# A change to a kernel

A Trainium2 kernel in Tile. Each change is traced through the code before it is run; then its result is given, and at the end why.

## The inputs

From the reference program:

~~~python
D_MODEL = 2048
BATCH = 1
SEQ = 256
DEPTH = 1
MEM_LEN = 256
RMS_EPS = 1e-6
MLSTM_HEADS = 4
MLSTM_WIDTH = D_MODEL // 2
MLSTM_V_DIM = MLSTM_WIDTH // MLSTM_HEADS
MLSTM_QK_DIM = MLSTM_V_DIM // 2
MLSTM_QK_WIDTH = MLSTM_HEADS * MLSTM_QK_DIM
MLSTM_CHUNK = 64
GATE_SOFTCAP = 15.0
RWKV_WIDTH = D_MODEL // 2
RWKV_HEAD = 64
RWKV_HEADS = RWKV_WIDTH // RWKV_HEAD
RWKV_DECAY_RANK = 64
RWKV_A_RANK = 64
RWKV_GATE_RANK = 160
RWKV_GN_EPS = 64e-5
MLSTM_COLS = (MLSTM_QK_WIDTH, MLSTM_QK_WIDTH, MLSTM_WIDTH, MLSTM_WIDTH, MLSTM_HEADS, MLSTM_HEADS)
RWKV_COLS = (RWKV_WIDTH, RWKV_WIDTH, RWKV_WIDTH, RWKV_DECAY_RANK, RWKV_A_RANK, RWKV_GATE_RANK)
MLSTM_TOTAL = sum(MLSTM_COLS)
RWKV_TOTAL = sum(RWKV_COLS)
GATE_TOTAL = 2 * D_MODEL
IN_COLS = MLSTM_TOTAL + RWKV_TOTAL + GATE_TOTAL
XATTN_HEADS = 4
XATTN_HEAD_DIM = 128
XATTN_WIDTH = XATTN_HEADS * XATTN_HEAD_DIM
D_FF = 4 * D_MODEL
CONV_WIDTH = 3
kernel_name = "hybrid_mlstm_rwkv7_gated_xattn_convffn"
~~~

The reference program's inputs, by name, type and shape:

~~~text
x: float32 [1, 256, 2048]
mem: float32 [1, 256, 2048]
mix_pre_norm: float32 [1, 2048]
w_in: float32 [1, 2048, 10536]
mlstm_b_i: float32 [1, 4]
mlstm_b_f: float32 [1, 4]
mlstm_head_norm: float32 [1, 1024]
rwkv_mu: float32 [1, 3360]
rwkv_w0: float32 [1, 1024]
rwkv_w_up: float32 [1, 64, 1024]
rwkv_a0: float32 [1, 1024]
rwkv_a_up: float32 [1, 64, 1024]
rwkv_g_up: float32 [1, 160, 1024]
rwkv_k_k: float32 [1, 1024]
rwkv_k_a: float32 [1, 1024]
rwkv_r_k: float32 [1, 16, 64]
rwkv_ln_g: float32 [1, 1024]
rwkv_ln_b: float32 [1, 1024]
w_branch_a: float32 [1, 1024, 2048]
w_branch_b: float32 [1, 1024, 2048]
w_mix_out: float32 [1, 2048, 2048]
mix_post_norm: float32 [1, 2048]
xattn_pre_norm: float32 [1, 2048]
mem_norm: float32 [1, 2048]
xattn_wq: float32 [1, 2048, 512]
xattn_wkv: float32 [1, 2048, 1024]
xattn_wo: float32 [1, 512, 2048]
xattn_post_norm: float32 [1, 2048]
ffn_pre_norm: float32 [1, 2048]
ffn_w_up: float32 [1, 2048, 16384]
ffn_conv_w: float32 [1, 3, 16384]
ffn_conv_b: float32 [1, 16384]
ffn_w_down: float32 [1, 8192, 2048]
ffn_post_norm: float32 [1, 2048]
~~~

## The kernel

This version passes the check below. Parts that the changes do not touch are left out, as marked.

~~~python
import math
from contextlib import ExitStack
import numpy as np
import concourse.bass as bass
import concourse.tile as tile
from concourse import mybir
F32 = mybir.dt.float32
F32R = mybir.dt.float32r
AF = mybir.ActivationFunctionType
ALU = mybir.AluOpType
AX = mybir.AxisListType
P = 128
D = 2048
S = 256
KD = D // P
EPS = 1e-6
GN_EPS = 64e-5
CAP = 15.0
DECAY = -math.exp(-0.5)
DFF = 8192
_COLS = [
    ("mixg", 16), ("xg", 16), ("mg", 16), ("fg", 16), ("hn", 8), ("mu", 27),
# ... lines 23 to 25 left out
PC = {}
# ... lines 27 to 30 left out
NPAR = _o
_CC = [("id", 128), ("sm", 64), ("im", 64), ("bd", 64)]
CC = {}
# ... lines 34 to 37 left out
NCON = _o
class Meter:
    def __init__(self, eng, fixed, per):
        self.eng, self.fixed, self.per, self.spent = eng, fixed, per, 0.0
    def __getattr__(self, name):
        f = getattr(self.eng, name)
        if name == "dma_start":
            return f
        def call(out, *a, **k):
            n = 1
            for w in out.shape[1:]:
                n *= w
            self.spent += self.fixed + self.per * n
            return f(out, *a, **k)
        return call
class Spread:
    RATE_D, RATE_A, CAP = 640.0, 820.0, 1200.0
    def __init__(self, act, dve):
        self.act, self.dve = act, dve
        self.bulk, self.back, self.chains = [], [], []
        self.cd = self.ca = 0.0
        self.tick = 0
    def _piece(self, s):
        d0, a0 = self.dve.spent, self.act.spent
        try:
            next(s["gen"])
        except StopIteration:
            s["done"] = True
        self.cd -= self.dve.spent - d0
        self.ca -= self.act.spent - a0
        if s["done"]:
            for l in (self.bulk, self.back, self.chains):
                if s in l:
                    l.remove(s)
    def add(self, gen, chain=0, phase=0, back=False, ahead_of=None, free=False):
        s = {"gen": gen, "done": False, "gap": chain, "next": self.tick + phase, "free": free}
        if ahead_of in self.back:
            self.back.insert(self.back.index(ahead_of), s)
        else:
            (self.chains if chain else self.back if back else self.bulk).append(s)
        return s
    def half(self):
# ... lines 80 to 82 left out
        for s in self.bulk[:1] + self.back[:2]:
            if self.cd > 0 and self.ca > 0 and not s["done"]:
                had = self.cd, self.ca
                self._piece(s)
# ... lines 87 to 92 left out
    def until(self, s, ready):
        while not ready():
            self._piece(s)
    def patience(self, s, n):
        for _ in range(n):
            if s["done"]:
                break
            yield
        self.need(s)
    def need(self, s):
        while s and not s["done"]:
            if s in self.bulk:
                self._piece(self.bulk[0])
            elif s in self.back:
                self._piece(self.back[0])
            else:
                self._piece(s)
def layer(tc, d, dbg=None):
    with ExitStack() as ctx:
        ctx.enter_context(tc.manual_schedule())
        _layer(ctx, tc, tc.nc, d, dbg or (lambda n, t: None))
def _layer(ctx, tc, nc, d, dbg):
# ... lines 115 to 117 left out
    cp = ctx.enter_context(tc.tile_pool(name="cp", bufs=1))
    wp = ctx.enter_context(tc.tile_pool(name="wp", bufs=4))
    mp = ctx.enter_context(tc.tile_pool(name="mp", bufs=1))
    pp = ctx.enter_context(tc.tile_pool(name="pp", bufs=4, space=bass.MemoryType.PSUM))
    def U(name, shape=None, dt=F32):
        return mp.tile(shape or [P, 8, S], dt, tag="U", bufs=7, name=name)
    def T2(name, shape=None, dt=F32):
        return mp.tile(shape or [P, 2, S], dt, tag="T2", bufs=6, name=name)
    def big(name, shape=None, dt=F32):
        return mp.tile(shape or [P, KD, S], dt, tag="big", bufs=2, name=name)
    def hT(name):
        return mp.tile([P, KD, S], F32R, tag="hT", bufs=2, name=name)
    def C(name, tag, shape=None, dt=F32):
        return mp.tile(shape or [P, S], dt, tag=tag, bufs=1, name=name)
    def small(name, shape, bufs=2):
        return mp.tile(shape, F32, tag="sm_" + name, bufs=bufs, name=name)
    def acc(name, shape=None):
        return pp.tile(shape or [P, 512], F32, tag="acc", bufs=4, name=name)
    def aux(name, shape=None):
        return pp.tile(shape or [P, 512], F32, tag="aux", bufs=4, name=name)
    def mm(out, lhsT, rhs, start=True, stop=True):
        pe.matmul(out, lhsT, rhs, start=start, stop=stop, skip_group_check=True)
    def keep_warm(n):
        q = aux("warm", [P, P])
        for _ in range(n):
            mm(q, ones.broadcast_to((P, P)), ones.broadcast_to((P, P)))
    x0 = [U("x0"), U("x1")]
    xq = [x0[c // 4][:, c % 4 * 2:c % 4 * 2 + 2] for c in range(8)]
    par = cp.tile([P, NPAR], F32, name="par")
    act.dma_start(par[:, 0:16], d["par"][:, 0:16])
    con = cp.tile([P, NCON], F32, name="con")
    up = C("up", "bg0", [P, 1024])
    def pcol(n, i=0, w=1):
        return par[:, PC[n] + i:PC[n] + i + w]
    def ccol(n, w, o=0):
        return con[:, CC[n] + o:CC[n] + o + w]
    ident = ccol("id", 128)
    E2 = [slice(0, 64), slice(64, 128)]
    mhalf = cp.tile([P, 16], F32, name="mhalf")
# ... lines 157 to 159 left out
    ones = cp.tile([P, 1], F32, name="ones")
    pool.memset(ones, 1.0)
    bones = cp.tile([P, P], F32R, name="bones")
# ... lines 163 to 167 left out
    seg = C("seg", "m1")
    pool.memset(seg, 1.0)
    pool.memset(seg[:, 0:S:64], 0.0)
    om = cp.tile([P, 27], F32, name="om")
    oka = cp.tile([P, 8], F32, name="oka")
    def rstd_of(out, ss, n, eps=EPS):
        v = small("var", [P, 8])[:, 0:out.shape[1]]
        dve.tensor_scalar(v, ss, 1.0 / n, eps, op0=ALU.mult, op1=ALU.add)
        pool.tensor_tensor(out, v, mhalf[:, 0:out.shape[1]], op=ALU.pow)
    def tables(name):
        nc.scalar.preload_act_table_set(name)
        act.spent += 1280.0
    def split(hi, lo, src):
        act.copy(hi, src)
        dve.tensor_sub(lo, src, hi)
    def split_gain(hi, lo, src, g):
        act.activation(hi, src, AF.Identity, scale=g)
        dve.scalar_tensor_tensor(lo, src, g, hi, op0=ALU.mult, op1=ALU.subtract)
    def bc(ap, n):
        return ap.unsqueeze(1).broadcast_to((ap.shape[0], n, ap.shape[1]))
    class Stat:
        def __init__(self, name, tag="ysb1", sq="au"):
            self.name, self.tag, self.sq = name, tag, sq
            self.rc = cp.tile([P, 2], F32, name=name + "_c")
            self.n = 0
            self.done = False
        def start(self):
            self.acc = C(self.name, self.tag, [P, 2, S])
        def square(self):
            return C("sq", f"{self.sq}{self.n % 2}", [P, 2, S])
        def add(self, src):
            if self.n == 0:
                self.start()
                act.activation(self.acc, src, AF.Square)
            else:
                q = self.square()
                act.activation(q, src, AF.Square)
                dve.tensor_add(self.acc, self.acc, q)
            self.n += 1
        def fold(self):
            dve.tensor_add(self.acc[:, 0], self.acc[:, 0], self.acc[:, 1])
        def ones_of(self, vs, start=False, stop=False):
            if start:
                self.q = aux("stb", [P, S])
            for i, v in enumerate(vs):
                mm(self.q, ones.broadcast_to((P, P)), v, start=start and i == 0, stop=stop and i + 1 == len(vs))
        def last(self):
            self.rb = cp.tile([P, S], F32, tag="strb", bufs=1, name=self.name + "_b")
            act.activation(self.rb, self.q, AF.Ln, scale=1.0 / D, bias=epsc)
            act.activation(self.rb, self.rb, AF.Exp, scale=-0.5)
            self.done = True
        def column(self):
            q = aux("st", [P, 2])
            for t in range(2):
                mm(q[:, t:t + 1], self.acc[:, 0, t * P:(t + 1) * P], ones, start=(t == 0))
            rstd_of(self.rc, q, D)
            self.done = True
        def row(self):
            q = aux("stb", [P, S])
            for t in range(2):
                mm(q[:, t * P:(t + 1) * P], self.rc[:, t:t + 1].broadcast_to((P, P)), ident)
            return q
        def column_of_sums(self, n=1):
            self.fold()
            for _ in range(n):
                yield
            self.column()
            self.done = False
            for _ in range(n):
                yield
            self.done = True
        def early_column(self):
            self.fold()
            for _ in range(5):
                yield
            self.column()
        def finish(self, n=2):
            yield from self.column_of_sums(n)
            self.rb = cp.tile([P, S], F32, tag="strb", bufs=1, name=self.name + "_b")
            dve.tensor_copy(self.rb, self.row())
            yield
    blocks = []
    def block(kind, srcs, xs, evac, before=None, cols=512, pool_=None, pre=None, bankwise=False, tail=0):
        blocks.append(dict(kind=kind, srcs=srcs, xs=xs, evac=evac, before=before, cols=cols,
                           pool=pool_ or acc, pre=pre, task=None, bankwise=bankwise, tail=tail))
        return blocks[-1]
    KICK = {16: 0, 26: 1, 32: 0, 52: 1, 60: 0, 104: 0, 108: 0, 111: 0, 116: 0, 117: 1, 120: 1, 134: 0, 140: 0, 144: 1,
            159: 1, 168: 0, 215: 0, 218: 1, 235: 0, 242: 0, 256: 0, 280: 1}
    class Feed:
        def __init__(self, order):
            self.kind = [k for k, s in order]
            self.src = [s for k, s in order]
            self.raw, self.st, self.nd, self.ns, self.nl = {}, {}, 0, 0, 0
            self.sm = [big(f"w0{i}", [P, 4, 2, 512]) for i in range(2)]
        def begin(self):
            r = self.raw[0] = self.sm[0][:, 0]
            for j in range(2):
                sp.dma_start(xq[0][:, j], d["x"][:, j])
                act.dma_start(r[:, j], self.src[0][:, j])
            act.dma_start(par[:, 16:NPAR], d["par"][:, 16:NPAR])
            act.activation(mhalf[:, 0:1], mhalf[:, 0:1], AF.Copy)
            self.nd = 1
        def dma(self, upto):
            while self.nd <= min(upto, len(self.src) - 1):
                s = self.src[self.nd]
                if self.nd < 8:
                    r = self.sm[self.nd // 4][:, self.nd % 4]
                else:
                    r = wp.tile(list(s.shape), F32, tag="raw", bufs=4, name="raw")
                sp.dma_start(r, s)
                self.raw[self.nd] = r
                self.nd += 1
        def staged(self, name, r, i):
            k, c = r.shape[1:]
            kick = KICK.get(i)
            e = -(-c // 64) * 64
            o = 0 if c >= 512 and self.kind[i] == "tm" else 16
            if kick is not None:
                o, e = (24, e + 24) if kick == 0 else (o, e + 8)
            w = wp.tile([P, 1024 + 128], F32R, tag=name, bufs=4, name=name)
            return w[:, o:o + k * e].rearrange("p (k c) -> p k c", k=k)[:, :, 0:c]
        def hi(self, upto):
            while self.ns <= min(upto, len(self.src) - 1):
                self.dma(self.ns)
                r = self.raw[self.ns]
                wh = self.staged("wh", r, self.ns)
                nc.scalar.copy(wh, r)
                self.st[self.ns] = [wh, None]
                self.ns += 1
        def first(self):
            r, wh, wl = self.raw.pop(0), self.staged("wh", self.src[0], 0), self.staged("wl", self.src[0], 0)
            nc.vector.tensor_copy(wh[:, 0], r[:, 0])
            for kj in range(2):
                x_split(0, kj)
                if kj:
                    nc.scalar.copy(wh[:, 1], r[:, 1])
                nc.vector.tensor_sub(wl[:, kj], r[:, kj], wh[:, kj])
            self.st[0] = [wh, wl]
            self.ns = self.nl = 1
        def lo(self, upto):
            self.hi(upto)
            while self.nl <= min(upto, len(self.src) - 1):
                r = self.raw.pop(self.nl)
                wl = self.staged("wl", r, self.nl)
                nc.vector.tensor_sub(wl, r, self.st[self.nl][0])
                self.st[self.nl][1] = wl
                self.nl += 1
    def halves(banks, wx, first, last, g):
        wh, wl, xh, xl = wx
        c = slice(g * S, (g + 1) * S)
        for t in range(2):
            o, r = banks[g][:, t], slice(t * P, t * P + P)
            mm(o, xh[:, r], wh[:, c], start=(first and t == 0), stop=False)
            mm(o, xl[:, r], wh[:, c], start=False, stop=False)
            mm(o, xh[:, r], wl[:, c], start=False, stop=last)
    def tm_products(o, t, c, wx, first, last):
        wh, wl, xh, xl = wx
        t = slice(t // P * P, t // P * P + P)
        c = slice(c, c + o.shape[1])
        mm(o, xh[:, t], wh[:, c], start=first, stop=False)
        mm(o, xl[:, t], wh[:, c], start=False, stop=False)
        mm(o, xh[:, t], wl[:, c], start=False, stop=last)
    def visits():
        out = []
        for b in blocks:
# ... lines 333 to 337 left out
            elif b is entry[0]:
                out += [(v, c, c + 1) for c in range(n) for v in entry]
            elif b is not entry[1]:
                out.append((b, 0, n))
        return out
    def run():
# ... lines 344 to 351 left out
        for b, c0, c1 in order:
            if c0 == 0:
                if len(pend) >= 2 and b["pool"] is acc:
                    side.need(pend[-2])
                if b["before"]:
# ... lines 357 to 359 left out
                for _ in range(n):
                    if b["pool"] is acc:
                        if len(ring) >= 4:
                            side.need(ring[-4]["task"])
# ... lines 364 to 366 left out
                if b["bankwise"]:
                    b["apart"] = aux("fm", [P, S])
            banks, nm, k = b["banks"], b["cols"] // P, b["k"]
            nk = sum(s.shape[1] for s in b["srcs"])
# ... lines 371 to 375 left out
            for ci, s in enumerate(srcs):
# ... lines 377 to 383 left out
                feed.dma(i + 6)
                wh, wl = feed.st.pop(i)
                for kj in range(s.shape[1]):
                    xh, xl = b["xs"](k) if kj else ahead
                    first, last = k == 0, k == nk - 1
                    if b["kind"] == "fm":
                        steps = []
                        for m in range(nm):
                            o = banks[m // 2][:, m % 2]
                            a, c = wh[:, kj, m * P:(m + 1) * P], wl[:, kj, m * P:(m + 1) * P]
                            steps.append([(o, a, xh, first and m % 2 == 0, False), (o, c, xh, False, last),
                                          (o, a, xl, False, False)])
                        if first and entry and b is entry[0]:
# ... lines 397 to 404 left out
                    elif b is xv:
                        for g in range(2):
                            halves(banks, (wh[:, kj], wl[:, kj], xh, xl), first, last, g)
                    else:
                        for g, o in enumerate(banks):
                            n = o.shape[1]
                            tm_products(o, g * P * n // b["cols"], g * n % b["cols"], (wh[:, kj], wl[:, kj], xh, xl),
                                        first, last)
                            if len(banks) == 4 and g == 1:
                                side.half()
# ... lines 415 to 419 left out
            if nt:
# ... lines 421 to 423 left out
                for s in tail:
                    w = feed.st.pop(i)
                    for kj in range(s.shape[1]):
                        steps.append((w[0][:, kj], w[1][:, kj]) + tuple(ahead[len(steps)]))
# ... lines 428 to 430 left out
                for g, o in enumerate(banks):
# ... lines 432 to 440 left out
                    else:
# ... lines 442 to 444 left out
                        for ti, (si, m) in enumerate(turns):
# ... lines 446 to 448 left out
                            c = slice((g * 2 + m) * P, (g * 2 + m + 1) * P)
                            q = b["apart"] if g and m else o[:, m]
                            mm(q, wh[:, c], xh, start=ti == 0 or (bool(g and m) and si == 0), stop=False)
                            mm(q, wh[:, c], xl, start=False, stop=False)
# ... lines 453 to 467 left out
    def W(name, blk):
        return [d[name][blk, c] for c in range(d[name].shape[1])]
    hh, hl = hT("hh"), hT("hl")
    xs0 = lambda k: (hh[:, k], hl[:, k])
    st0 = Stat("st0")
    def x_split(c, j):
        split_gain(hh[:, c * 2 + j], hl[:, c * 2 + j], xq[c][:, j], pcol("mixg", c * 2 + j))
    def x_piece(c):
        for j in range(2):
            x_split(c, j)
    def x_load(c):
        sp.dma_start(xq[c], d["x"][:, c * 2:c * 2 + 2])
# ... lines 480 to 493 left out
    def pre_sm(ci, feed):
        if ci == 0:
            sp.dma_start(up[0:64], d["w_up"])
        if ci == 1:
            sp.dma_start(up[64:128], d["a_up"])
    M, tasks = {}, {}
    flip = [0]
    def PR():
        flip[0] += 1
        if flip[0] % 2:
            M["pr"] = C("pr", "bg1", [P, 2, 2, S])
        return M["pr"][:, 1 - flip[0] % 2]
    def shiftmix(out, pr, mi, rows=slice(0, P)):
        act.activation(out[rows], pr[rows], AF.Copy, scale=om[rows, mi:mi + 1])
        dve.scalar_tensor_tensor(out[rows, 1:S], pr[rows, 0:S - 1], pcol("mu", mi)[rows], out[rows, 1:S],
                                 op0=ALU.mult, op1=ALU.add)
    def statistic():
        dve.tensor_scalar(om, pcol("mu", 0, 27), -1.0, 1.0, op0=ALU.mult, op1=ALU.add)
        dve.tensor_scalar(oka, pcol("ka", 0, 8), -1.0, 1.0, op0=ALU.mult, op1=ALU.add)
        for c in (6, 7):
            st0.add(xq[c])
            yield
        yield from st0.finish(3)
    def sm_evac(ps):
        s1, s2 = T2("smw"), C("smr", "mt1", [P, 2, 96])
        pool.memset(s2, 0.0)
        for t in range(2):
# ... lines 521 to 524 left out
        for _ in range(3):
# ... lines 526 to 530 left out
        for t in range(2):
            pe.transpose(p2[0:96, t * P:(t + 1) * P], s2[:, t], ident)
        wa, gl = C("wa", "m0"), T2("gl")
        gl0, gl1 = gl[:, 0], gl[:, 1]
        shiftmix(wa, pr[:, 0], 24)
# ... lines 536 to 538 left out
        R = [T2("rows") for _ in range(4)]
# ... lines 540 to 543 left out
        act.activation(wa[0:64], wa[0:64], AF.Tanh)
        tasks["smr"] = side.add(sm_rest(wa, gl0, gl1), back=True)
        yield
    def sm_rest(wa, gl0, gl1):
# ... lines 548 to 560 left out
        for _ in range(4):
# ... lines 562 to 580 left out
    cols = cp.tile([P, 8, 4], F32, name="cols")
    enm = cp.tile([P, 2, 4], F32, name="enm")
    IS, YQ, YF = 6, 2, 2
    CI = {(0, 0): 0, (0, 1): 1, (0, 2): 2, (0, 3): 3, (1, 2): 4, (1, 3): 5}
    id4 = cp.tile([4, 4], F32R, name="id4")
    def gates():
        act.copy(id4, con[0:4, 0:4])
        RT = M["rows"]
        R = [RT[i // 2][0:4, i % 2] for i in range(8)]
# ... lines 590 to 634 left out
        for _ in range(4):
# ... lines 636 to 648 left out
        for _ in range(4):
# ... lines 650 to 671 left out
    pce = cp.tile([P, 8, 4], F32, name="pce")
    def r_evac(hf):
        def gen(ps):
            if hf == 0:
                yield from statistic()
                M["rr"] = U("rr")
            for g in range(2):
                pr = PR()
                dve.tensor_mul(pr, ps[g], bc(st0.rb, 2))
                yield
                for j in range(2):
                    p = hf * 4 + g * 2 + j
                    shiftmix(M["rr"][:, p], pr[:, j], p)
                yield
# ... lines 686 to 707 left out
        KR, BK, at, lw, rr = M["KR"], M["BK"], M["at"], M["lw"], M["rr"]
# ... lines 709 to 754 left out
    def head_sums(name, v):
        h, l = T2("hsh", dt=F32R), T2("hsl", dt=F32R)
        yield
        split(h, l, v)
        for _ in range(4):
            yield
        q = aux(name, [P, 2, S])
        for j in range(2):
            mm(q[:, j], bones, h[:, j], stop=False)
            mm(q[:, j], bones, l[:, j], start=False)
        return q
    def inverses():
        yield from side.patience(tasks["k"], 60)
        KR, BK = M["KR"], M["BK"]
        flat = lambda v: v.rearrange("p a b -> p (a b)")
        L = C("L", "au0", [P, 32, 32])
# ... lines 771 to 786 left out
        A = C("A", "au1", [P, 32, 32])
# ... lines 788 to 807 left out
    def start_rwkv():
        if M.get("inv") and ("v", 0) in M and ("v", 1) in M and "r" not in tasks:
            tasks["r"] = side.add(rwkv(), chain=GAP, phase=4)
# ... lines 811 to 835 left out
    def bonus(hf):
        yield from side.patience(tasks["k"], 60)
        M["bv"] = M["vT"]
        for g in range(2):
            p0 = hf * 4 + g * 2
            q = yield from head_sums("bon", M["rr"][:, p0:p0 + 2])
            dve.tensor_mul(M["bv"][:, p0:p0 + 2], q, M["vT"][:, p0:p0 + 2])
            yield
    T = [cp.tile([P, 4, 64], F32, name=f"T{hf}") for hf in range(2)]
    GAP = 3
    def rwkv():
# ... lines 847 to 850 left out
        H = range(2)
# ... lines 852 to 856 left out
        au = [C("au", f"au{hf}", [P, 2, 2, 4, 64]) for hf in H]
# ... lines 858 to 862 left out
        def gram(c, hf):
            qs = [aux("gram", [P, 4, 128]) for _ in H]
            for j in range(4):
                for e in H:
                    mm(qs[e][:, j], flat(BK[E2[e], hf * 4 + j, c]), flat(KR[E2[e], hf * 4 + j, c]))
            def evac():
                for e in H:
                    dve.tensor_mul(ab[hf][:, e], qs[e][:, :, 0:64], bc(sm, 4))
                    dve.tensor_mul(gr[hf][c % 2][:, e], qs[e][:, :, 64:128], bc(im, 4))
            return evac
        def turn(q, c, hf, js):
            for j in js:
                pe.transpose(q[:, j - js[0]], flat(BK[:, hf * 4 + j, c]), ident)
        def inverse(c, hf, k):
            return cmt[:, k, :, hf * 16 + c * 4:hf * 16 + c * 4 + 4].rearrange("p s j -> p j s")
        def diagonal(c):
            for hf in H:
                dve.tensor_copy(m0[:, hf], inverse(c, hf, 0))
        def transposed(c):
            for hf in H:
                dve.tensor_mul(mt[hf].rearrange("p j (b s) -> p j b s", b=2),
                               inverse(c, hf, 1).unsqueeze(2).broadcast_to((P, 4, 2, 32)), bd)
        def values(c):
            for hf in H:
                v = vt[E2[c % 2], c // 2, hf * 512:(hf + 1) * 512].rearrange("p (j e v) -> p e j v", j=4, e=2)
                for e in H:
                    act.copy(uv[hf][E2[1 - e], e], v[:, e])
        def carried(c):
            for hf in H:
                for e in H:
                    act.copy(ab[hf][E2[e], e], KR[E2[e], hf * 4:hf * 4 + 4, c, 0])
                    act.copy(uv[hf][E2[e], e], T[hf][E2[e]])
        def quarter(name, c, js, more):
            q = aux(name, [P, 512])
            if more:
                turn(q[:, 256:512].rearrange("p (j t) -> p j t", j=2), c, 1, js)
            return q, q[:, 0:256].rearrange("p (h j s) -> p h j s", h=2, j=4)
        def level1(q, v, more):
            for hf, j, e in heads:
                mm(v[quart[1][e], hf, j], ab[hf][quart[0][e], e, j, 32:64], m0[quart[0][e], hf, j])
            def evac():
                act.copy(m1[quart[1][0]], v[quart[1][0]])
                dve.tensor_copy(m1[quart[1][1]], v[quart[1][1]])
                if more:
                    act.copy(flat(bkt[1][:, 0:2]), q[:, 256:512])
            return evac
# ... lines 909 to 915 left out
        yield
        level1(*quarter("lv1", 0, (0, 1), True), True)()
        yield
        for c in range(4):
# ... lines 920 to 945 left out
            if c == 2:
                yield from turned(0, ysb_done)
                yield
            q = aux("U", [P, 2, 4, 64])
# ... lines 950 to 1000 left out
            if c % 2:
                ysb_done = ysb
                yield from norm(ysb, [gr[hf][1].rearrange("p e j t -> p (e j) t") for hf in H])
        yield from turned(1, ysb)
        tasks["hb"] = side.add(hb_split(), back=True)
    def norm(ysb, sqs):
        for hf, y in enumerate(ysb):
# ... lines 1008 to 1036 left out
    def q_evac(i):
        def gen(ps):
            if i == 0:
                yield from side.patience(tasks["k"], 12)
                M["qk"] = U("qk")
            qk = M["qk"]
            for g in range(2):
                o = qk[:, i * 4 + g * 2:i * 4 + g * 2 + 2]
                if i == 0:
                    dve.tensor_mul(o, ps[g], bc(st0.rb, 2))
                else:
                    dve.scalar_tensor_tensor(o, ps[g], 128 ** -0.5, bc(st0.rb, 2), op0=ALU.mult, op1=ALU.mult)
                yield
            if i == 1:
# ... lines 1051 to 1061 left out
    def vm_evac(n):
        def gen(ps):
            if n == 0:
                M["vm"] = U("vm", [P, 2, 1024])
            for t in range(2):
                act.activation(M["vm"][:, t, n * 512:(n + 1) * 512], ps[t], AF.Copy, scale=st0.rc[:, t:t + 1])
            yield
        return gen
    def o_evac(n):
        def gen(ps):
            if n == 0:
                side.need(tasks["bon", 1])
                M["so"] = U("so", [P, 2, 1024])
            for t in range(2):
                act.activation(M["so"][:, t, n * 512:(n + 1) * 512], ps[t], AF.Sigmoid, scale=st0.rc[:, t:t + 1])
            yield
            if n == 1:
                tasks["ml"] = side.add(mlstm(), chain=6)
        return gen
    def need_ha():
        side.need(o1["task"])
        side.need(tasks["ml"])
    def mlstm():
        pw, vm, so = M["pw"], M["vm"], M["so"]
        M["pws"] = T2("pws")
        dve.tensor_add(M["pws"].rearrange("p a b -> p (a b)").rearrange("p (h q) -> p h q", h=4),
                        pw[:, :, 128:256], pw[:, :, 256:384])
        for t in range(2):
# ... lines 1090 to 1107 left out
            for h in range(4):
                if h % 2 == 0:
                    jk = T2("jk")
                act.activation(jk[:, h % 2], qn[h // 2][:, h % 2], AF.Square, scale=rd[:, h:h + 1],
                               accum_out=ssh[:, h:h + 1])
# ... lines 1113 to 1131 left out
    def hb_split():
        need_ha()
        gl0, gl1 = M["gl"]
        gup = [C("gup", f"au{i}", [P, 2, 512]) for i in range(2)]
        for i, w in enumerate(gup):
            sp.dma_start(w[:, 0], d["g_up"][0:128, i * 512:i * 512 + 512])
            sp.dma_start(w[0:32, 1], d["g_up"][128:160, i * 512:i * 512 + 512])
        hb = [U(f"hb{i}", dt=F32R) for i in range(2)]
        M["hb"] = hb
        gs, g3 = T2("gs", dt=F32R), C("g3", "m0", dt=F32R)
        split(gs[:, 0], gs[:, 1], gl0)
        act.copy(g3[0:32], gl1[0:32])
# ... lines 1144 to 1170 left out
    def gate_evac(i, cb):
        def gen(ps):
            sg = [T2("sg") for _ in range(2)]
            M["sg", i, cb] = sg
            for g in range(2):
                dve.tensor_mul(sg[g], ps[g], bc(st0.rb, 2))
                act.activation(sg[g], sg[g], AF.Sigmoid)
                yield
        return gen
# ... lines 1180 to 1190 left out
                    dve.tensor_mul(pa, ps[g], sg[g])
                else:
                    dve.tensor_mul(sg[g], ps[g], sg[g])
                    dve.tensor_add(sg[g], sg[g], pa)
                    split(M["mg"][0][:, s2], M["mg"][1][:, s2], sg[g])
                yield
        return gen
    def y_evac(b, st, key, gname):
        def gen(ps):
            if b == 0:
                M[key] = [U("z0"), U("z1")]
            z = M[key][b // 2]
            def carry(g, js=(0, 1), src=None):
                for j in js:
                    m = (b % 2) * 4 + g * 2 + j
                    act.activation(z[:, m], ps[g][:, j] if src is None else src, AF.Copy, scale=pcol(gname, b * 4 + g * 2 + j))
            for g in range(2):
                st.add(ps[g])
                carry(g)
                yield
            if b == 3:
                yield from st.column_of_sums()
        return gen
    def y_last(b, st, key, gname):
        def carry(src, m):
            act.activation(M[key][b // 2][:, (b % 2) * 4 + m], src, AF.Copy, scale=pcol(gname, b * 4 + m))
        def after(ps):
            st.add(ps[0])
            st.fold()
        def mid(ps):
            M["sql"] = C("sql", "bg0", [P, 2, S])
            act.activation(M["sql"][:, 0], ps[1][:, 0], AF.Square)
            for j in range(2):
                carry(ps[0][:, j], j)
            st.ones_of((st.acc[:, 0], M["sql"][:, 0]), start=True)
        def gen(ps):
            end = xo3["apart"]
            act.activation(M["sql"][:, 1], end, AF.Square)
            st.ones_of((M["sql"][:, 1],), stop=True)
            carry(ps[1][:, 0], 2)
            st.last()
            yield
            carry(end, 3)
            yield
        return after, mid, gen
    def part(v, k2):
        return v[k2 // 4][:, (k2 % 4) * 2:(k2 % 4) * 2 + 2]
    class Residual:
        def __init__(self, st, key, st2, hi, lo, gname, early):
            self.a = (st, key, hi, lo, gname)
            self.early, self.stats = early, None
            self.st2, self.ready = st2, 0
            self.task = side.add(self.run(), chain=2 if early else 0)
        def run(self):
            st, key, hi, lo, gname = self.a
            z, xr = M[key], M["xr"]
            for _ in range(10):
                if st.done:
                    break
                yield
            while not st.done:
                side._piece(side.bulk[0])
            if self.early:
                rb = st.row()
            else:
                rb = st.rb
                keep_warm(5)
            def parts(i, js=(0, 1)):
                for j in js:
                    k = i * 2 + j
                    act.activation(hi[:, k], part(xr, i)[:, j], AF.Identity, scale=pcol(gname, k))
                for j in js:
                    k = i * 2 + j
                    dve.scalar_tensor_tensor(lo[:, k], part(xr, i)[:, j], pcol(gname, k), hi[:, k],
                                             op0=ALU.mult, op1=ALU.subtract)
                self.ready = i + 1
            def scale(i):
                dve.tensor_mul(part(z, i), part(z, i), bc(rb, 2))
            def add(i):
                dve.tensor_add(part(xr, i), part(xr, i), part(z, i))
            if self.early:
                yield
            a, x = part(z, 0), part(xr, 0)
            for j in range(2):
                dve.tensor_mul(a[:, j], a[:, j], rb)
                dve.tensor_add(x[:, j], x[:, j], a[:, j])
            if self.early:
                scale(1)
                parts(0)
# ... lines 1280 to 1283 left out
            for i in range(1, 8):
                if i == 1:
                    add(1)
                if i < 7:
                    scale(i + 1)
                    add(i + 1)
                parts(i)
                if i == 1 and not self.early:
                    side.more()
                if self.early:
                    self.st2.add(part(xr, i - 1))
                    if i == 7:
                        self.st2.add(part(xr, 7))
                        self.stats = side.add(self.st2.early_column(), chain=1, free=True)
                elif i == 6:
                    self.stats = side.add(self.squares(), chain=1)
                yield
        def squares(self):
            for i in range(8):
                self.st2.add(part(M["xr"], i))
                yield
            for _ in range(2):
                yield
            yield from self.st2.finish(2)
        def wait(self, n):
            for _ in range(n):
                if self.stats and self.stats["done"]:
                    break
                yield
            side.need(self.task)
            side.need(self.stats)
        def tile(self, k):
            n = min(k // 2 + (3 if self.early else 2), 8)
            side.until(self.task, lambda: self.ready >= n)
            return self.a[2][:, k], self.a[3][:, k]
    block("fm", W("w_in", 0), xs0, r_evac(0), pre=pre_r0)
    block("tm", [d["w_sm"][c] for c in range(8)], xs0, sm_evac, cols=296, pre=pre_sm)
    block("fm", W("w_in", 1), xs0, r_evac(1))
    for hf in range(2):
        block("fm", W("w_in", 2 + hf), xs0, k_evac(hf))
    for hf in range(2):
        block("fm", W("w_in", 4 + hf), xs0, v_evac(hf))
    def drain_bulk():
        while side.bulk:
            side._piece(side.bulk[0])
    block("fm", W("w_in", 6), xs0, q_evac(0))
    block("fm", W("w_in", 7), xs0, q_evac(1), )
    for n in range(2):
        block("tm", W("w_in", 8 + n), xs0, vm_evac(n))
    for n in range(2):
        o1 = block("tm", W("w_in", 10 + n), xs0, o_evac(n))
    def need_hb():
        side.need(tasks["r"])
        side.need(tasks["hb"])
    sty = Stat("sty")
    stm = Stat("stm", "ysb0")
    def mem_prep():
        M["mh"], M["ml"] = hT("mh"), hT("ml")
        ts = []
        for c in range(10):
            if c % 2 == 0 and c < 8:
                ts.append(C("mem", f"bg{c // 2 % 2}", [P, 4, S]))
                sp.dma_start(ts[c // 2], d["mem"][:, c * 2:c * 2 + 4])
            if c >= 2:
                t = ts[c // 2 - 1][:, c % 2 * 2:c % 2 * 2 + 2]
                for j in range(2):
                    k = c * 2 - 4 + j
                    split_gain(M["mh"][:, k], M["ml"][:, k], t[:, j], pcol("mg", k))
                stm.add(t)
            yield
        yield from stm.finish()
    def start_mem():
        tasks["mem"] = side.add(mem_prep(), chain=3)
    def gated(i, cb, before):
        xs = lambda k: (M[("ha", "hb")[i]][0][:, k], M[("ha", "hb")[i]][1][:, k])
        return block("fm", W("w_br", i * 4 + cb), xs, br_evac(i, cb), before=before)
    AHEAD = 2
# ... lines 1361 to 1370 left out
    def load_x():
        M["xr"] = [U("xr0"), U("xr1")]
        for i in range(2):
            sp.dma_start(M["xr"][i], d["x"][:, i * 8:i * 8 + 8])
    def mo_xs(k):
        if k == 12:
            side.need(br["task"])
        return M["mg"][0][:, k], M["mg"][1][:, k]
    for b in range(4):
        block("fm", W("w_mo", b), mo_xs, y_evac(b, sty, "z1", "postg"),
              before=load_x if b == 1 else None)
    stx = Stat("stx")
    mxs = lambda k: (M["mh"][:, k], M["ml"][:, k])
    def start_res1():
        side.need(tasks["mem"])
        M["qh"] = big("qh", dt=F32R), big("ql", dt=F32R)
        M["res"] = Residual(sty, "z1", stx, M["qh"][0], M["qh"][1], "xg", True)
        tables("natural_log_exp_and_others")
    def kx_evac(ps):
        M["kT"] = [T2("kT") for _ in range(2)]
        for g in range(2):
            dve.tensor_mul(M["kT"][g], ps[g], bc(stm.rb, 2))
        yield
    def qx_evac(ps):
        M["qT"] = [T2("qT") for _ in range(2)]
        for g in range(2):
            act.copy(M["qT"][g], ps[g])
        tasks["sm"] = side.add(stagger([softmax(h) for h in range(4)]), chain=1, free=True)
        yield
    def vx_half(ps, g):
        if g == 0:
            M["xv"] = C("xv", "bg0", [P, 2, 512])
        for t in range(2):
            act.activation(M["xv"][:, t, g * S:(g + 1) * S], ps[g][:, t], AF.Copy, scale=stm.rc[:, t:t + 1])
    def vx_evac(ps):
        yield
    def stagger(gens):
        live, left = [], list(gens)
        live.append(left.pop(0))
        next(live[0])
        yield
        yield from M["res"].wait(4)
        n = 1
        while live or left:
# ... lines 1415 to 1423 left out
    def softmax(h):
        qT, kT = M["qT"], M["kT"]
        q = aux("xsc", [P, 2, S])
        for t in range(2):
            mm(q[:, t], qT[h // 2][:, h % 2, t * P:(t + 1) * P], kT[h // 2][:, h % 2])
        mx = small("mx", [P, 2], bufs=4)
        dve.tensor_reduce(mx, q, axis=AX.X, op=ALU.max)
        yield
        yield
        if h == 0:
            yield from M["res"].wait(4)
            M["spr"] = C("spr", "bg1", [P, 2, 2, S])
            M["sx"] = small("sx", [P, 2, 2], bufs=1)
            for i, sc in enumerate((128 ** -0.5, -128 ** -0.5)):
                dve.tensor_scalar(M["sx"][:, i], stx.rc, sc, None, op0=ALU.mult)
# ... lines 1439 to 1447 left out
        for _ in range(3):
# ... lines 1449 to 1453 left out
        if h % 2 == 0:
            M["pTs", h // 2] = C("pT", f"au{h // 2}", [P, 2, 2, S])
        M["pT", h] = M["pTs", h // 2][:, h % 2]
        act.copy(M["pT", h], q)
        yield
    def xo():
        M["oT"] = U("oT", [P, 2, 4, S], F32R)
        for h2 in range(2):
            q = aux("xo", [P, 2, S])
            for j in range(2):
                h = h2 * 2 + j
                for mt in range(2):
                    mm(q[:, j], M["xv"][:, mt, h * P:(h + 1) * P], M["pT", h][:, mt], start=(mt == 0), stop=(mt == 1))
            split(M["oT"][:, 0, h2 * 2:h2 * 2 + 2], M["oT"][:, 1, h2 * 2:h2 * 2 + 2], q)
            yield
    xk = block("fm", W("w_xk", 0), mxs, kx_evac, before=start_res1)
    xv = block("tm", W("w_xv", 0), mxs, vx_evac, tail=2)
    xq_ = block("fm", W("w_xq", 0), lambda k: M["res"].tile(k), qx_evac)
    st3 = Stat("st3")
    def need_o():
        side.need(tasks["sm"])
        side.need(xv["task"])
        side.need(side.add(xo()))
    for b in range(4):
        after, mid, gen = y_last(b, st3, "z2", "xpostg")
        xo3 = block("fm", W("w_xo", b), lambda k: (M["oT"][:, 0, k], M["oT"][:, 1, k]),
                    gen if b == 3 else y_evac(b, st3, "z2", "xpostg"), before=need_o if b == 0 else None, bankwise=b == 3)
        xo3["after"], xo3["mid"] = after, mid
    stf = Stat("stf")
    def start_ffn():
        M["cv"] = C("cv", "ysb0", [P, 4, P])
        act.dma_start(M["cv"], d["conv"])
        side.need(xo3["task"])
        M["res"] = Residual(st3, "z2", stf, hT("fh"), hT("fl"), "fg", False)
    M["ac"] = []
    def actile(k):
        while len(M["ac"]) <= (k // 16 if k < 32 else 2 + (k - 32) // 8):
            n = len(M["ac"])
            M["ac"].append(big("ac") if n < 2 else U("ac"))
        return M["ac"][k // 16][:, k % 16] if k < 32 else M["ac"][2 + (k - 32) // 8][:, (k - 32) % 8]
    def fu_evac(b):
        def gen(ps):
# ... lines 1496 to 1498 left out
            def base(i):
                for j in range(2):
                    f = i * 64 + b * 2 + j
                    act.activation(tt[i][j], us[i][:, j], AF.Identity, scale=cv[:, 2, f:f + 1], bias=cv[:, 3, f:f + 1])
            def taps(i):
                for j in range(2):
                    f = i * 64 + b * 2 + j
                    o, u = tt[i][j], us[i][:, j]
                    dve.scalar_tensor_tensor(o[:, 1:S], u[:, 0:S - 1], cv[:, 1, f:f + 1], o[:, 1:S],
                                             op0=ALU.mult, op1=ALU.add)
                    dve.scalar_tensor_tensor(o[:, 2:S], u[:, 0:S - 2], cv[:, 0, f:f + 1], o[:, 2:S],
                                             op0=ALU.mult, op1=ALU.add)
            if b == 0:
                yield from M["res"].wait(30)
                side.add(x_tokens(), chain=8)
            dve.tensor_mul(us[0], ps[0], bc(stf.rb, 2))
            yield
            base(0)
            dve.tensor_mul(us[1], ps[1], bc(stf.rb, 2))
            yield
            base(1)
# ... lines 1520 to 1529 left out
    def fu_xs(b):
        def xs(k):
            if b == 31 and k == 12:
                asplit(0)
                asplit(2)
            return M["res"].tile(k)
        return xs
    entry = []
    for b in range(32):
        fu = block("fm", W("w_fu", b), fu_xs(b), fu_evac(b),
              before=start_ffn if b == 0 else None, pool_=aux if b == 2 else acc)
        if b < 2:
            entry.append(fu)
    M["as"] = {}
    def asplit(k):
        if k not in M["as"]:
# ... lines 1546 to 1548 left out
            else:
                a = mp.tile([P, 1024 + 128], F32R, tag=f"au{n % 2}", bufs=1, name="as")[:, 0:1024]
# ... lines 1551 to 1571 left out
    def x_tokens():
        M["xt"] = []
        for f in range(4):
            if f % 2 == 0:
                M["xt"].append(U("xt", [P, 2, 1024]))
            for t in range(2):
                q = aux("xt", [P, 4, P])
                for j in range(4):
                    k = f * 4 + j
                    pe.transpose(q[:, j], M["xr"][k // 8][:, k % 8, t * P:(t + 1) * P], ident)
                act.copy(M["xt"][f // 2][:, t, f % 2 * 512:f % 2 * 512 + 512], q.rearrange("p a b -> p (a b)"))
                yield
    def load_gain():
        M["gain"] = mp.tile([P, D], F32, tag="hT", bufs=2, name="gain")
        sp.dma_start(M["gain"], d["fpg"].partition_broadcast(P))
    def fd_evac(n):
        def gen(ps):
            if n:
                z = mp.tile([P, 2, 1024], F32, tag="hT", bufs=2, name="z3")
# ... lines 1591 to 1593 left out
            if n == 0:
                M["ssq"], M["rco"] = small("ssq", [P, 2, 4], bufs=1), small("rco", [P, 2], bufs=1)
            ssq, rco = M["ssq"], M["rco"]
            def squares(g):
                jk = T2("jk", [P, 512])
                act.activation(jk, ps[g], AF.Square, accum_out=ssq[:, g // 2, n * 2 + g % 2:n * 2 + g % 2 + 1])
            def gain(g):
                c = slice(g % 2 * 512, g % 2 * 512 + 512)
                dve.tensor_mul(z[:, g // 2, c], ps[g], M["gain"][:, n * 1024 + c.start:n * 1024 + c.stop])
            def before_last(t):
                ss = M["sso"] = small("sso", [P, 1], bufs=2)
                dve.tensor_reduce(ss, ssq[:, t, 0:3], axis=AX.X, op=ALU.add)
                dve.tensor_scalar(ss, ss, 1.0 / D, EPS, op0=ALU.mult, op1=ALU.add)
            def finish(t):
                r = rco[:, t:t + 1]
                act.activation(r, ssq[:, t, 3:4], AF.Ln, scale=1.0 / D, bias=M["sso"])
                act.activation(r, r, AF.Exp, scale=-0.5)
            def result(t, c):
                f = slice(c % 2 * 512, c % 2 * 512 + 512)
                x, z_ = M["xt"][c // 2][:, t, f], M["z3", c // 2][:, t, f]
                if t and c == 0:
                    diag = C("diag", "ysb0", [P, P])
                    act.activation(diag, ident, AF.Copy, scale=rco[:, t:t + 1])
                    mm(M["sum"], diag, z_, start=False)
                    act.copy(x, M["sum"])
                else:
                    dve.scalar_tensor_tensor(x, z_, rco[:, t:t + 1], x, op0=ALU.mult, op1=ALU.add)
                (act if t and c == 0 else sp).dma_start(d["out"][t, :, c * 512:c * 512 + 512], x)
# ... lines 1622 to 1630 left out
            squares(1)
            finish(0)
            gain(1)
            result(0, 0)
# ... lines 1635 to 1642 left out
            squares(3)
            finish(1)
            gain(3)
            for c in (0, 1, 2, 3):
# ... lines 1647 to 1649 left out
    for n in range(2):
        block("tm", W("w_fd", n), ax(n), fd_evac(n), cols=1024, pool_=acc if n else aux,
              tail=4 if n else 0)
    run()
    drain_bulk()
def _blocks(w, cols):
    k, n = w.shape
    kp = 1024 // cols
    return np.ascontiguousarray(w.reshape(k // (P * kp), kp, P, n // cols, cols).transpose(3, 0, 2, 1, 4))
def _ptile(v):
    return np.ascontiguousarray(v.reshape(-1, P).T)
def constants():
    con = np.zeros((P, NCON), np.float32)
    i = np.arange(P)
    con[:, CC["id"]:CC["id"] + 128] = np.eye(P)
    j = np.arange(64)
    con[:, CC["sm"]:CC["sm"] + 64] = (i % 64)[:, None] < j[None]
    con[:, CC["im"]:CC["im"] + 64] = (i % 64)[:, None] <= j[None]
    con[:, CC["bd"]:CC["bd"] + 64] = (i % 64)[:, None] // 32 == j[None] // 32
    return con
# ... lines 1670 to 1676 left out
    def put(n, v, rows=P):
        par[:rows, PC[n]:PC[n] + v.shape[1]] = v
# ... lines 1679 to 1718 left out
def kernel(**inputs):
    import concourse.bacc as bacc
    from concourse.bass_utils import run_bass_kernel_spmd
    arrays = {f"in_{k}_dram": np.ascontiguousarray(v) for k, v in prepare(inputs).items()}
    nc = bacc.Bacc("TRN2", target_bir_lowering=False, num_devices=1, dynamic_dma_scratch_size=2048)
    d = {k[3:-5]: nc.dram_tensor(k, v.shape, mybir.dt.from_np(v.dtype), kind="ExternalInput").ap()
         for k, v in arrays.items()}
    d["out"] = nc.dram_tensor("out_0_dram", (2, P, D), F32, kind="ExternalOutput").ap()
    with tile.TileContext(nc) as tc:
        layer(tc, d)
    r = run_bass_kernel_spmd(nc, [arrays], core_ids=[0])
    return np.asarray(r.results[0]["out_0_dram"]).reshape(1, S, D)
~~~

## The check

Each version is built for the chip and then run in the instruction-level simulator with its race detector on. The run must end, and the outputs must be finite and agree with the reference within bounds. A version can fail by a data race, a semaphore race, a deadlock, NaN or inf, wrong values, a read of memory that it has not written, or a refusal by the build. The simulator fills memory that was never written with NaN and refuses most reads of bytes that still belong to an earlier tile. Tile gives a tile its slot at its first write; tiles of one tag take their slots in the order in which the code first writes them, while other ready work may be reordered; a deadlock over slots is found when the kernel is built.

## Change 1, to the kernel above

~~~diff
--- before.py
+++ after.py
@@ -186,8 +186,8 @@
     def bc(ap, n):
         return ap.unsqueeze(1).broadcast_to((ap.shape[0], n, ap.shape[1]))
     class Stat:
-        def __init__(self, name, tag="ysb1", sq="au"):
-            self.name, self.tag, self.sq = name, tag, sq
+        def __init__(self, name, tag="ysb1", sq="au", apart=False):
+            self.name, self.tag, self.sq, self.apart = name, tag, sq, apart
             self.rc = cp.tile([P, 2], F32, name=name + "_c")
             self.n = 0
             self.done = False
@@ -212,7 +212,10 @@
             for i, v in enumerate(vs):
                 mm(self.q, ones.broadcast_to((P, P)), v, start=start and i == 0, stop=stop and i + 1 == len(vs))
         def last(self):
-            self.rb = cp.tile([P, S], F32, tag="strb", bufs=1, name=self.name + "_b")
+            if self.apart:
+                self.rb = T2(self.name + "_b")[:, 0]
+            else:
+                self.rb = cp.tile([P, S], F32, tag="strb", bufs=1, name=self.name + "_b")
             act.activation(self.rb, self.q, AF.Ln, scale=1.0 / D, bias=epsc)
             act.activation(self.rb, self.rb, AF.Exp, scale=-0.5)
             self.done = True
@@ -241,6 +244,14 @@
             for _ in range(5):
                 yield
             self.column()
+        def finish_row(self, n=2):
+            self.fold()
+            for _ in range(n):
+                yield
+            self.ones_of((self.acc[:, 0],), start=True, stop=True)
+            yield
+            self.last()
+            yield
         def finish(self, n=2):
             yield from self.column_of_sums(n)
             self.rb = cp.tile([P, S], F32, tag="strb", bufs=1, name=self.name + "_b")
@@ -1209,7 +1220,7 @@
                 carry(g)
                 yield
             if b == 3:
-                yield from st.column_of_sums()
+                yield from st.finish_row()
         return gen
     def y_last(b, st, key, gname):
         def carry(src, m):
@@ -1250,10 +1261,8 @@
                 yield
             while not st.done:
                 side._piece(side.bulk[0])
-            if self.early:
-                rb = st.row()
-            else:
-                rb = st.rb
+            rb = st.rb
+            if not self.early:
                 keep_warm(5)
             def parts(i, js=(0, 1)):
                 for j in js:
@@ -1304,7 +1313,7 @@
                 yield
             for _ in range(2):
                 yield
-            yield from self.st2.finish(2)
+            yield from self.st2.finish_row()
         def wait(self, n):
             for _ in range(n):
                 if self.stats and self.stats["done"]:
@@ -1335,7 +1344,7 @@
     def need_hb():
         side.need(tasks["r"])
         side.need(tasks["hb"])
-    sty = Stat("sty")
+    sty = Stat("sty", apart=True)
     stm = Stat("stm", "ysb0")
     def mem_prep():
         M["mh"], M["ml"] = hT("mh"), hT("ml")
~~~

### Trace

1. The diff, in order.
 - `Stat.__init__` gains `apart`, a Python flag stored on the object.
 - `last()` puts `rb` either in `T2(self.name + "_b")[:, 0]` (tag T2, 6 slots, [128,2,256] F32) or, as before, in tag "strb" (1 slot).
 - A new `finish_row` runs fold, yields, `ones_of` into an aux bank, one yield, `last()`, one yield.
 - `y_evac` at b == 3 calls `finish_row` in place of `column_of_sums`.
 - `Residual.run` takes `rb = st.rb` in both modes; `keep_warm(5)` stays for the late one.
 - `squares` ends in `finish_row` in place of `finish(2)`.
 - `sty` is made with `apart=True`.

2. Which statistics take the new path? `y_evac` is built with `sty` for all four w_mo blocks, and with `st3` for w_xo b = 0..2 only, since b == 3 takes `gen` from `y_last`. So the `y_evac` hunk reaches `sty` alone. `squares` runs only where `early` is False, on `st2` = `stf`. `st0` and `stm` still call `finish`, `stx` calls `early_column`, and `st3` calls `last()` in `y_last`.

3. Does anyone still read `rc` of `sty` or `stf`, which is no longer written? The old early path read it through `st.row()`, now gone. Apart from `row()`, which `finish` still calls for `st0` and `stm`, printed reads of `rc` are `st0.rc` in `vm_evac`/`o_evac`, `stm.rc` in `vx_half` and `stx.rc` in `softmax`, all still written by `column()`. `fu_evac` reads `stf.rb`, which `last()` writes. Some of `fu_evac` and `fd_evac` is left out; the printed lines show no such read.

4. The new matmul: `self.ones_of((self.acc[:, 0],), start=True, stop=True)`. With one v, i = 0, so start and stop are both True. `q` is [128,256] F32, 1 KiB, inside one 2 KiB bank; lhsT is `ones.broadcast_to((P, P))`, rhs is [128,256] F32. Contraction is over the 128 partitions, so every row of q holds per-token totals.
 Are all channels in? Each `add` squares a [128,2,256] piece; four blocks with two banks give 8 adds = 16 × 128 = 2048 channels, and `fold` adds half 1 into half 0. `last()` scales by 1/D = 1/2048. For `stf`, 8 parts of 2 give 2048 too. The number of terms matches D.

5. The formula: `Ln(q/D + eps)`, then `Exp(-0.5 * ...)` gives (mean + eps)^-0.5, what `rstd_of` gave with pow. `epsc` is defined in a left-out part, but `last()` already uses it for `st3`. Does the approximation cost too much? The Trainium skill on ScalarE gives exp an error of up to 165 ULP in [1,2), about 2e-5 relative. Two normalisations take that in, and `st3` and the final output already do so; no visible line makes it a failure. A table not loaded at that moment is a matter of a load: the skill says the back end places one before each activation that needs it. `tables(...)` runs in `start_res1`, which may come after the first Ln and then only costs time.

6. Why `apart`: would tag "strb" with one slot be safe for `sty`? `stm.rb` lives there until `kx_evac` reads it, while the early residual needs `sty.rb` before that or around it. With `apart=True`, `sty.rb` never asks for that slot, so no cycle forms there. For `stf.rb` the earlier owner is `st3.rb`. Its readers are `scale(1)`..`scale(7)` and the two muls on part 0. In the loop, i = 1 issues scale(2), and i = 6 issues scale(7), all before `side.add(self.squares(), chain=1)` at i == 6. So each read of `st3.rb` is written in the code before `stf.last()` writes the slot.

7. Can T2 run out or deadlock? `sty_b` needs the slot of a T2 tile six earlier. The preceding T2 tiles are the `sg` pairs of the gated blocks; `mo_xs` at k == 12 does `side.need(br["task"])`, so the final branch evacuation has been issued before w_mo block 0 ends, well ahead of b == 3. `mem_prep` uses tags bg, hT and au, not T2. After `sty_b` come kT ×2 and qT ×2: 5 live of 6. The next request past slot six needs one of these free, such as `sty_b`. Its last reader is `scale(7)` of the early residual; `tile(15)` asks for n = min(7+3, 8) = 8, so `until` drives `ready` to 8 before w_xq finishes, ahead of `qx_evac`. Softmax is partly left out; its T2 use, if any, comes with `sty_b`'s readers already issued or soon to be. This closes without a cycle.

8. Is only half of `sty_b` written a problem? `[:, 0]` is written in full by Ln before Exp reads it, and all readers take this [128,256] view. `bc(rb, 2)` uses `unsqueeze(1)` on the AP, giving [128,2,256]; `inverse(...)` views are unsqueezed the same way. Operands are SBUF, partition 0, F32, legal on VectorE; half 1 is never read.

9. The `done` flag. `Residual.run` loops `while not st.done: side._piece(side.bulk[0])`. Can `bulk[0]` be missing? For `sty` the generator sits in the bulk list until after `last()` sets `done`, because a further yield follows it. `finish_row` therefore sets `done` with `rb` already written, whereas `Residual` reads `st.rb` only afterwards. For `stf`, `wait` needs `self.stats` to end, which is after `last()`.

10. PSUM slots: `q` in aux is held across one yield until Ln reads it. Could four further aux tiles be written inside that gap, with PE blocked on an ACT read still to be issued? For `sty`, the candidate is `stm.finish` with at most "st" and "stb": two. For `stf`, `fu` b == 2 takes two aux banks, and `x_tokens` starts only after `wait`. At most two, so together with `q` they do not fill the four aux slots. The old early path held its row bank through all eight scales, so pressure falls.

11. `acc` reuse: `sty.acc` is tag "ysb1", and `stx.start()` takes the same slot from inside the residual, after `done`, so after the matmul that reads `sty.acc`. Tile orders that write behind the read. `fold` on VectorE writes acc before PE reads it, and Tile tracks that dependency.

12. Weighing: the riskiest new access is the T2 slot for `sty_b`; `side.need(br["task"])` frees its predecessors and `tile(15)` retires its readers. The remaining doubt lies in left-out T2 users and in the shifted meter order. No fault stands on the printed lines, so the version is expected to pass.

Verdict before the run: it passes the check (chance of passing: 83 in 100).

### Result

The version passed the check.

## Why change 1 passed

A near version deadlocked:

~~~text
DeadlockException: Deadlock detected!
Tile sty_b_8754 (needed by I-8755, InstActivation from kernel.py::51) is waiting for a slot of tag 'strb' of pool 'cp' (bufs=1); all of that tag's slots are held by stm_b_8227.
Tile raw_8800 (needed by I-8801, InstDMACopy from kernel.py::285) is waiting for a slot of tag 'raw' (without tag= or offset=, a tile's tag is its name) of pool 'wp' (bufs=4); all of that tag's slots are held by raw_8660, raw_8695, raw_8726, raw_8761.
If the tiles on a line above must be live at the same time, raise bufs= for their tag or give some of them another tag.
  line 1733, in kernel: with tile.TileContext(nc) as tc:
~~~

From that version to this one:

~~~diff
--- before.py
+++ after.py
@@ -187,6 +187,6 @@
         return ap.unsqueeze(1).broadcast_to((ap.shape[0], n, ap.shape[1]))
     class Stat:
-        def __init__(self, name, tag="ysb1", sq="au"):
-            self.name, self.tag, self.sq = name, tag, sq
+        def __init__(self, name, tag="ysb1", sq="au", apart=False):
+            self.name, self.tag, self.sq, self.apart = name, tag, sq, apart
             self.rc = cp.tile([P, 2], F32, name=name + "_c")
             self.n = 0
@@ -213,5 +213,8 @@
                 mm(self.q, ones.broadcast_to((P, P)), v, start=start and i == 0, stop=stop and i + 1 == len(vs))
         def last(self):
-            self.rb = cp.tile([P, S], F32, tag="strb", bufs=1, name=self.name + "_b")
+            if self.apart:
+                self.rb = T2(self.name + "_b")[:, 0]
+            else:
+                self.rb = cp.tile([P, S], F32, tag="strb", bufs=1, name=self.name + "_b")
             act.activation(self.rb, self.q, AF.Ln, scale=1.0 / D, bias=epsc)
             act.activation(self.rb, self.rb, AF.Exp, scale=-0.5)
@@ -1342,5 +1345,5 @@
         side.need(tasks["r"])
         side.need(tasks["hb"])
-    sty = Stat("sty")
+    sty = Stat("sty", apart=True)
     stm = Stat("stm", "ysb0")
     def mem_prep():
~~~

The place most likely to break was the slot that the early residual's row takes. `last()` writes `sty.rb` at the end of the w_mo blocks, while `mem_prep` has already run or is running `stm.finish`, whose `rb` sits in tag "strb", `bufs=1`. `stm.rb` is read by `kx_evac` (`dve.tensor_mul(M["kT"][g], ps[g], bc(stm.rb, 2))`), the evacuation of block `xk`, whose matmuls are written after the w_mo blocks and after `start_res1`. So that slot cannot be freed before `sty.rb` is needed.

The near version shows it: `sty_b_8754` waits for tag 'strb', held by `stm_b_8227`, at the first ACT write, likely the Ln in `last()`. The `raw_8800` line is likely its consequence: ACT, stuck on I-8755, no longer makes the `wh` copies, and the VectorE `tensor_sub` in `lo`, the last reader of a raw tile, needs them.

Here `apart=True` sends `sty.rb` to `T2(self.name + "_b")[:, 0]`, six slots, so the request never meets `stm.rb`. The other "strb" user that changed path, `stf`, follows `st3`, whose reads in `scale(7)` are written before `squares` is added.

The deciding rule, from the message and the check's text: a tile takes its slot at its first write, and with one slot the earlier tile's last reader must be able to run first.

On a chip. No chip run of this version is shown, and a pass in the simulator leaves that open.

The trace in hindsight. Step 6 decided it: `stm.rb` lives in "strb" until `kx_evac`, and `apart=True` keeps `sty.rb` out.

Step 10's "The old early path held its row bank through all eight scales, so pressure falls" is true of the early residual, the path that it names, and does not carry over to `stf`: `stf`'s old path copied its row to SBUF at once, and the new one holds its bank across one yield until Ln.

Step 7's tag list for `mem_prep` leaves out "ysb0" (`stm.acc`) and "strb" (`stm.rb`), though its point that T2 is not among them stands. Step 7 rests partly on left-out lines (`softmax`, `br_evac`), and step 10's count of aux tiles in the gap was an estimate; the pass shows that neither led to a fault in this build. Step 3's left-out `fu_evac` and `fd_evac` lines are settled too.

To carry over. When a change makes a statistic write its row into a one-slot tag, find the tag's current holder and check that its last reader is written before the new first write; a separate tag removes that dependency.
